# A change to a kernel

A Trainium2 kernel in raw Bass. Each change is traced through the code before it is run; then its result is given, and at the end why.

## The inputs

From the reference program:

~~~python
D_MODEL = 1024
BATCH = 1
SEQ = 256
DEPTH = 2
HEAD_DIM = 64
N_HEADS_A = D_MODEL // (2 * HEAD_DIM)
N_HEADS_B = D_MODEL // (2 * HEAD_DIM)
N_HEADS_C = D_MODEL // (2 * HEAD_DIM)
A_WIDTH = N_HEADS_A * HEAD_DIM
B_WIDTH = N_HEADS_B * HEAD_DIM
HYB_IN = 3 * A_WIDTH + 3 * B_WIDTH + N_HEADS_B
DIFF_QK = 2 * N_HEADS_C * HEAD_DIM
DIFF_V = N_HEADS_C * 2 * HEAD_DIM
D_FF = 2816
CONV_WIDTH = 3
ROPE_THETA = 10000.0
DILATED_PATTERNS = ((128, 1), (512, 4), (2048, 16))
BLOCK_Q = 128
NORM_EPS = 1e-6
SUBLN_EPS = 1e-5
N_EVEN = (DEPTH + 1) // 2
N_ODD = DEPTH // 2
CHUNK = 64
Q_BLOCK = 128
EPS = 1e-6
A_HEADS = 8
A_NOPE = 64
A_ROPE = 32
A_VDIM = 64
A_QLORA = 256
A_KVLORA = 128
B_HEADS = 4
B_DIM = 64
POOL_WINDOWS = (2, 4, 8, 16)
POOL_CH = 64
A_WIDTH_2 = A_HEADS * A_VDIM
B_WIDTH_2 = B_HEADS * B_DIM
C_WIDTH = len(POOL_WINDOWS) * POOL_CH
D_MIX = A_WIDTH_2 + B_WIDTH_2 + C_WIDTH
A_IN = A_QLORA + A_KVLORA + A_ROPE
B_IN = 3 * B_WIDTH_2
D_IN = A_IN + B_IN + C_WIDTH
def setup_inputs(seed=0):
    out = dict(first_inputs(seed))
    for name, value in second_inputs(seed + 1).items():
        if name != "x":
            out[name + "_2"] = value
    return out
def setup_inputs(seed=0):
    import zlib
    import numpy as np
    out = dict(_drawn_inputs(seed))
    spreads = {}
    factors = {'q_norm_g_2': 5.3,
     'kv_norm_g_2': 3.049,
     'final_g_2': 21.821,
     'pool_scale_2': 2.824,
     'b_group_2': 15.222}
    for name, (base, spread) in spreads.items():
        noise = np.random.default_rng([zlib.crc32(name.encode()), seed]).standard_normal(out[name].shape)
        drawn = base * np.exp(spread * noise) if base else spread * noise
        out[name] = __import__('jax').numpy.asarray(drawn.astype(out[name].dtype))
    for name, factor in factors.items():
        out[name] = (out[name] * factor).astype(out[name].dtype)
    return out
~~~

## The kernel

This version passes the check below. Parts that the changes do not touch are left out, as marked.

~~~python
import math
import numpy as np
import concourse.bass as bass
from concourse import mybir
from contextlib import ExitStack
F32 = mybir.dt.float32
F32R = mybir.dt.float32r
ALU = mybir.AluOpType
ACT = mybir.ActivationFunctionType
AX = mybir.AxisListType
P = 128
S = 256
NT = S // P
D = 1024
KT = D // P
HD = 64
DFF = 2816
FT = DFF // P
NFB = FT // 2
NE = 32
NG = 4
EG = NE // NG
DE = 256
LAYERS = 2
CH = 2048
RING = 3
AHEAD = 2
NEG = -1e30
EPS = 1e-6
# ... lines 30 to 33 left out
G0W, G1W, G2W = 416, 512, 512
C_FB = 0
C_HYB = 1
C_HYB_OUT = C_HYB + 12
C_FFN = [C_HYB_OUT + 4, 0]
C_DIFF = C_FFN[0] + 3 * NFB
C_DIFF_OUT = C_DIFF + 12
C_FFN[1] = C_DIFF_OUT + 4
C_LAYER = [C_FFN[1] + 3 * NFB, 0]
C_IN2, C_UQ, C_UKV, C_OUT2, C_ROUTER, C_MOE = 0, 6, 7, 8, 12, 13
C_PER_LAYER = C_MOE + 3 * NE
C_LAYER[1] = C_LAYER[0] + C_PER_LAYER
NCHUNK = C_LAYER[1] + C_PER_LAYER
def _columns(fields):
    at, out = 0, {}
    for name, n in fields:
        out[name] = (at, at + n)
        at += n
# ... lines 52 to 65 stand in the diff
def t_layer(l, j):
    return 6 + 4 * l + j
def build(nc, x, stream, small, const, fgain, out):
    es = ExitStack()
    with es:
        def sb(name, shape, dt=F32):
            return es.enter_context(nc.sbuf_tensor(name, shape, dt))
        def sem(name):
            return es.enter_context(nc.semaphore(name))
        raw = sb("raw", [P, RING, CH])
        wh = sb("w_high", [P, RING, CH], F32R)
        wl = sb("w_low", [P, RING, CH], F32R)
        h = sb("residual", [P, NT, D])
        tok = sb("tok", [P, NT, D])
        xh = sb("x_high", [P, KT, S], F32R)
        xl = sb("x_low", [P, KT, S], F32R)
# ... lines 82 to 103 left out
        gl = sb("hid_low", [P, 2, 2, S], F32R)
# ... lines 105 to 111 stand in the diff
        crs = sb("c_rstd", [P, 4])
        hss = sb("head_ssq", [P, 16])
        hrs = sb("head_rstd", [P, 16])
# ... lines 115 to 128 stand in the diff
        spread = spare_v[:, NT * NG * P:].rearrange("p (g t) -> p g t", g=NG)
        ys = kT[:, 0:4, :].rearrange("p a s -> p (a s)")
        x_over, hid_over = qT[:, 0:4, :].rearrange("p a s -> p (a s)").rearrange("p (k j) -> p k j", k=KT), qT[:, 4, :]
        chunk_over = tok[:, :, :].rearrange("p t d -> p (t d)")
        route_f = sb("route_values", [P, 32])
# ... lines 134 to 152 stand in the diff
        conv_init, conv_ready, silu_ready, hid_ready, g_high, g_low = map(sem, (
            "conv_init", "conv_ready", "silu_ready", "hid_ready", "hid_high_ready", "hid_low_ready"))
        m_silu, m_hid, m_tr, m_high, m_low = map(sem, (
            "expert_silu_ready", "expert_hid_ready", "expert_hid_transposed", "expert_high_ready", "expert_low_ready"))
        zero_ready = sem("zero_ready")
        goh_ready, place_done, pick_ready, spread_done, spread_ready, share_ready, comb_done, route_ready = map(sem, (
            "group_one_hot_ready", "places_done", "pick_ready", "spread_done", "spread_ready", "share_ready",
            "combine_done", "route_ready"))
        gx_done, gx_high, gx_low, ys_ready, sc_done, sc_read = map(sem, (
            "slots_gathered", "slots_high_ready", "slots_low_ready", "group_result_ready", "scatter_done", "scatter_added"))
        over_turn = [sem(f"overflow_turn{l}") for l in range(LAYERS)]
        over_in = [sem(f"overflow_chunk_in{l}") for l in range(LAYERS)]
        c_ssq_ready, c_rstd_ready, c_tok_ready, mla_group, mla_q_copied = map(sem, (
            "c_ssq_ready", "c_rstd_ready", "c_tok_ready", "mla_group_done", "mla_q_copied"))
        z_done, na_ready, ln_ready, sp_ready, cum_done, d_ready, a_ready, spv_done, so_done = map(sem, (
# ... lines 168 to 175 stand in the diff
            return con[:, lo + a:hi if b is None else lo + b]
        def ps(name, a=0, b=None):
            lo, hi = SMALL[name]
            return sml[:, lo + a:hi if b is None else lo + b]
        ident = cs("ident")
# ... lines 181 to 190 stand in the diff
                sync.dma_start(raw[:, u, :], stream[bass.ds(c, 1)].squeeze(0) if not isinstance(c, int) else stream[c])\
                    .then_inc(chunk_in[u], 16)
# ... lines 193 to 199 left out
        def _(pool):
            step = [0]
            def link(ins):
                step[0] += 1
                ins.then_inc(pool_step, 1)
                pool.wait_ge(pool_step, step[0])
# ... lines 206 to 220 stand in the diff
            rms()
            for l in range(LAYERS):
                rms()
                pool.wait_ge(c_ssq_ready, l + 1)
                link(nc.gpsimd.tensor_tensor(msq[:, 0:4], cssq[:, :], cs("inv_c"), ALU.mult))
                link(nc.gpsimd.tensor_scalar(msq[:, 4:8], msq[:, 0:4], 1.0, EPS, ALU.mult, ALU.add))
                nc.gpsimd.tensor_tensor(crs[:, :], msq[:, 4:8], cs("minus_half", 0, 4), ALU.pow).then_inc(c_rstd_ready, 1)
# ... lines 228 to 237 left out
        def _(act):
            step = [0]
            norm = [0]
            def link(ins):
                step[0] += 1
                ins.then_inc(act_step, 1)
                act.wait_ge(act_step, step[0])
            def split(c, off=0):
                if isinstance(off, int) and c + RING * off >= NCHUNK:
                    return
                u = c % RING
                act.wait_ge(chunk_in[u], (off + c // RING) * 16 + 16)
# ... lines 250 to 264 stand in the diff
                for b in range(T_BANKS[q]):
                    act.wait_ge(t_done, T_BASE[q] + b + 1)
                    for k in range(2 * b, min(2 * b + 2, nk)):
                        ins = nc.scalar.activation(dst[:, k, :], B[4 + b][:, (k % 2) * S:(k % 2) * S + S], ACT.Copy,
                                                   scale=gain(k))
# ... lines 270 to 292 left out
            def projections(c0, qk_first, attention):
                for g in range(6):
                    c = c0 + 2 * g
                    split(c + AHEAD)
                    if 1 <= g <= 4:
                        n = qk_first + g - 1
                        qkT_copy(n, (qT, kT)[(g - 1) % 2], 4 * ((g - 1) // 2))
                    split(c + 1 + AHEAD)
                    if g >= 4:
                        copy_v(c + 1, 2 * (g % 2), 512 * (g - 4))
            def plain(c0, n):
                for c in range(c0, c0 + n):
                    split(c + AHEAD)
# ... lines 306 to 343 left out
            def moe(l):
# ... lines 345 to 405 left out
                with act.If(act.value_load(route_i[0:1, 0:1], min_val=0, max_val=1)):
# ... lines 407 to 412 left out
                    nc.scalar.activation(comb[:, 0, :], B[7][:, 0:EG], ACT.Copy).then_inc(turn_is, 1)
                    with act.Fori(0, EG) as e:
# ... lines 415 to 417 left out
                        nc.scalar.activation(hid_over, B[6][:, 0:2 * P], ACT.Copy).then_inc(turn_is, 1)
                    act.wait_ge(turn_is, 3 + 7 * EG)
# ... lines 420 to 433 stand in the diff
            link(nc.scalar.activation(f_w[2], f_w[1], ACT.Exp))
            nc.scalar.activation(f_w[3], f_w[2], ACT.Ln, bias=1.0).then_inc(f_ln, 1)
# ... lines 436 to 444 stand in the diff
            act.wait_ge(lam_sum, 1)
            nc.scalar.activation(lamb[:, 2:4], lamb[:, 0:2], ACT.Exp).then_inc(lam_exp, 1)
# ... lines 447 to 455 stand in the diff
                c0 = C_LAYER[l]
                rms(5 + 2 * l)
                high(t_layer(l, 0), xh, lambda k: ps("norm1_g", l * KT + k, l * KT + k + 1), c0)
                plain(c0, 2)
                act.wait_ge(chunk_used, c0 + 2)
# ... lines 461 to 494 left out
                for s in range(4):
# ... lines 496 to 498 left out
                    nc.scalar.activation(sw[:, s % 2, :], sw[:, s % 2, :], ACT.Ln, bias=1.0).then_inc(ln_ready, 1)
                    act.wait_ge(d_ready, k + 1)
                    nc.scalar.activation(sd[:, s % 2, :], sd[:, s % 2, :], ACT.Exp).then_inc(a_ready, 1)
                act.wait_ge(pool_d, l + 1)
# ... lines 503 to 511 stand in the diff
                act.wait_ge(r_dif, l + 1)
                nc.scalar.activation(rw[:, 13, 0:2], rw[:, 12, 0:2], ACT.Exp).then_inc(r_exp2, 1)
# ... lines 514 to 516 left out
        def _(dve):
            step = [0]
            tt, ts, stt = nc.vector.tensor_tensor, nc.vector.tensor_scalar, nc.vector.scalar_tensor_tensor
            def link(ins):
                step[0] += 1
                ins.then_inc(dve_step, 1)
                dve.wait_ge(dve_step, step[0])
            def split(c, off=0):
                if isinstance(off, int) and c + RING * off >= NCHUNK:
                    return
                u = c % RING
                dve.wait_ge(w_high, off * RING + (c + 1))
                tt(wl[:, u, :], raw[:, u, :], wh[:, u, :].bitcast(F32), ALU.subtract).then_inc(w_low, 1)
            def plain(c0, n):
# ... lines 531 to 539 stand in the diff
                    dve.wait_ge(t_high, T_BASE[q] + b + 1)
                    for k in range(2 * b, min(2 * b + 2, nk)):
                        ins = stt(dst[:, k, :], B[4 + b][:, (k % 2) * S:(k % 2) * S + S], gain(k),
                                  hi[:, k, :].bitcast(F32), ALU.mult, ALU.subtract)
                    ins.then_inc(t_low, 1)
# ... lines 545 to 567 left out
            def attention(first, n, masks, scale, dv, diff, last):
# ... lines 569 to 600 left out
                for a in range(n):
                    if a + 2 < n:
                        scores(a + 2)
# ... lines 604 to 617 stand in the diff
                def tile(f, fi, u, buf):
                    w0 = sml[:, bass.ds(f + cw, 1)]
                    w1 = sml[:, bass.ds(f + (cw + FT), 1)]
                    dve.wait_ge(conv_init, fi + 1)
                    stt(conv[:, u, 1:S], B[4 + u][:, 0:S - 1], w1, conv[:, u, 1:S], ALU.mult, ALU.add)\
                        .then_inc(conv_ready, 1)
                    dve.wait_ge(conv_ready, fi * 2 + 1)
# ... lines 625 to 635 left out
                with dve.Fori(0, (NFB - 1) // 2) as i:
                    for j in range(2):
                        c = c0 + 2 + 3 * j
                        split(c + AHEAD, i * 2)
                        split(c + 1 + AHEAD, i * 2)
                        for u in range(2):
# ... lines 642 to 648 stand in the diff
                wide = lambda j, n: col(j).unsqueeze(2).broadcast_to([P, NT, n])
                io = lambda name, n: cs(name, 0, n).unsqueeze(1).broadcast_to([P, NT, n])
                def one_hot(src, best, eq, at, dst, n):
                    link(tt(A3(eq, n), src, wide(best, n), ALU.is_equal))
# ... lines 653 to 663 stand in the diff
                tt(A3(1, NG), g_log, wide(0, NG), ALU.subtract).then_inc(r_sub, 1)
                dve.wait_ge(place_done, l + 1)
                dve.wait_ge(goh_ready, l + 1)
                at = B[7][:, 128:140]
# ... lines 668 to 707 left out
            def moe(l):
# ... lines 709 to 762 left out
                with dve.If(dve.value_load(route_i[0:1, 0:1], min_val=0, max_val=1)):
# ... lines 764 to 772 left out
                    for half in range(2):
                        for t in range(NT):
                            cols = slice(half * 512, half * 512 + 512)
# ... lines 776 to 803 stand in the diff
            dve.wait_ge(f_ln, 1)
            dve.wait_ge(f_neg, 1)
            link(tt(f_w[5], f_w[4], f_w[3], ALU.add))
            link(nc.vector.memset(f_w[2], 1.0))
            nc.vector.tensor_tensor_scan(f_w[4], f_w[2], f_w[5], 0.0, ALU.mult, ALU.add)\
                .then_inc(negc_ready, 1)
            def projections(c0, qk_first, kinds):
                for g in range(6):
                    c = c0 + 2 * g
                    plain(c, 2)
                    if g < 4:
                        kinds(g, qk_first + g, c + 1, 2 * (g % 2))
# ... lines 816 to 820 left out
            def kinds1(g, n, c, banks):
                rope(n, c, banks, *(("cos_q", "sin_q"), ("cos_k", "sin_k"))[g % 2])
            projections(C_HYB, 0, kinds0)
# ... lines 824 to 833 stand in the diff
            dve.wait_ge(lam_exp, 1)
            link(tt(lamb[:, 5:6], lamb[:, 3:4], lamb[:, 2:3], ALU.subtract))
# ... lines 836 to 844 left out
            for t in range(NT):
# ... lines 846 to 855 stand in the diff
                c0 = C_LAYER[l]
# ... lines 857 to 909 left out
                for t in range(NT):
                    for r in range(2):
                        o, f = (w.rearrange("p (j r d) -> p j r d", j=2, r=2)[:, :, r, :]
                                for w in (tok[:, t, 768:1024], ps("pool_scale", l * 256, l * 256 + 256)))
# ... lines 914 to 923 stand in the diff
            gained(9, 2)
        @block.tensor
        def _(pe):
            mm = nc.tensor.matmul
            def product(o, ah, al, bh, bl, start, stop, **kw):
# ... lines 929 to 949 stand in the diff
                    for k in range(2 * b, min(2 * b + 2, nk)):
                        for t in range(NT):
                            at = (k % 2) * S + t * P
                            ins = nc.tensor.transpose(B[4 + b][:, at:at + P], src[:, t, k * P:(k + 1) * P], ident)
                    ins.then_inc(t_done, 1)
            def ready(q):
                pe.wait_ge(t_low, T_BASE[q + 1])
            def qk_transposes(n, width=P):
                for t in range(NT):
# ... lines 959 to 961 left out
                    for j in range(4):
# ... lines 963 to 976 stand in the diff
                def scores(a):
# ... lines 978 to 1006 left out
                for a in range(n):
                    if a + 2 < n:
                        scores(a + 2)
# ... lines 1010 to 1036 stand in the diff
                    pe.wait_ge(w_low, off * RING + (c + 1))
# ... lines 1038 to 1048 stand in the diff
                        c = c0 + 2 + 3 * j
                        for u in range(2):
                            up(i * 4 + (f0 + 2 + 2 * j + u), u, c + u, i * 2)
                        pe.wait_ge(g_low, i * 4 + (f0 + 2 * j + 2))
                        down(c + 2, i * 2, j, False)
                pe.wait_ge(g_low, f0 + FT)
                down(c0 + 3 * NFB - 1, 0, 0, True)
            def moe(l):
# ... lines 1057 to 1079 left out
                def up(e, c, off, g, between=None):
                    for j in range(2):
                        s = (c + j) % RING
                        pe.wait_ge(w_low, off * RING + (c + j + 1))
                        if j == 0 and e is not None:
                            pe.wait_ge(m_hid, e)
                        for kk in range(4):
                            k = 4 * j + kk
                            x_of = slice((g % 2) * P, (g % 2 + 1) * P)
                            ins = product(B[4][:, :], xh[:, k, x_of], xl[:, k, x_of],
                                          wh[:, s, kk * 512:(kk + 1) * 512], wl[:, s, kk * 512:(kk + 1) * 512],
                                          k == 0, k == KT - 1)
                        ins.then_inc(chunk_used, 1)
                        if j == 0 and between is not None:
                            between()
# ... lines 1095 to 1156 left out
                with pe.If(pe.value_load(route_i[0:1, 0:1], min_val=0, max_val=1)):
# ... lines 1158 to 1170 left out
                    with pe.Fori(0, EG) as e:
# ... lines 1172 to 1184 left out
                        for half in range(2):
                            for k in range(2):
                                lo = k * D + half * 512
# ... lines 1188 to 1191 left out
                    for half in range(2):
                        for t in range(NT):
# ... lines 1194 to 1216 stand in the diff
            pe.wait_ge(qkT_ready, 8)
            pe.wait_ge(negc_ready, 1)
# ... lines 1219 to 1249 stand in the diff
                    if j == 0:
                        transposes(t_layer(l, 1), c_tok, 2 * l + 2, 3, c_tok_ready)
# ... lines 1252 to 1254 left out
                pe.wait_ge(w_low, c0 + C_UQ + 1)
# ... lines 1256 to 1311 left out
                for g in range(4):
                    r = slice((g % 2) * HD, (g % 2 + 1) * HD)
                    lo = SMALL["pool_w"][0] + l * 2 * HD + (g // 2) * HD
                    for t in range(NT):
                        at = t * P + (g // 2) * HD
                        ins = mm(B[5 if g % 2 else 7][:, at:at + HD], dT[r, g // 2, t * P:(t + 1) * P],
# ... lines 1318 to 1336 stand in the diff
    f = np.float32
    con = np.zeros((P, CONST_N), f)
    def put(name, a):
        lo, hi = CONST[name]
        con[0:a.shape[0], lo:hi] = a.reshape(a.shape[0], hi - lo)
# ... lines 1342 to 1384 left out
    put("inv_c", np.tile(np.array([1 / 256, 1 / 128] * 2, f), (P, 1)))
# ... lines 1386 to 1390 left out
    def put(c, part):
        part = part.reshape(P, -1)
        out[c, :, 0:part.shape[1]] = part
    def columns(c, w, groups):
        for lo, hi in groups:
# ... lines 1396 to 1411 left out
        up, down = a["ffn_w_up"][l], a["ffn_w_down"][l]
# ... lines 1413 to 1417 left out
        c0 = C_LAYER[l]
# ... lines 1419 to 1431 left out
def _small(a):
    small = np.zeros((P, SMALL_N), np.float32)
    def put(name, part):
        lo, hi = SMALL[name]
        small[0:part.shape[0], lo:hi] = part.reshape(part.shape[0], hi - lo)
    def columns(w):
        return w.reshape(-1, P).T
    def rows(w):
        return np.broadcast_to(w.reshape(1, -1), (P, w.size))
# ... lines 1441 to 1444 left out
    put("c_g", columns(np.concatenate([a["q_norm_g_2"], a["kv_norm_g_2"]], axis=1)))
    put("subln", columns(a["diff_subln"]))
# ... lines 1447 to 1453 stand in the diff
    return small
# ... lines 1455 to 1469 left out
~~~

## The check

Each version is built for the chip and then run in the instruction-level simulator with its race detector on. The run must end, and the outputs must be finite and agree with the reference within bounds. A version can fail by a data race, a semaphore race, a deadlock, NaN or inf, wrong values, a read of memory that it has not written, or a refusal by the build. The simulator fills memory that was never written with NaN and refuses most reads of bytes that still belong to an earlier tile. The race detector takes semaphore waits and drains, with what follows from them, as order. Queue order serves between TensorE's matmuls and transposes, except in the row-tile case below; on another engine it does not order a compute instruction's write after an earlier compute instruction's read, whatever the distance. It also counts as data races, when nothing orders them, two engines on one PSUM bank and 32-partition quadrant, reads included; two matmuls from different row tiles of one tiling mode into one bank and quadrant; and two Pool instructions in which different Q7 cores both read or both write the same 16 partitions, the cores being counted from each operand's start partition. A wait on an engine's compute instruction covers its earlier compute instructions. Most reads of SBUF or PSUM bytes last written under another tensor's name are refused, padding included.

## Change 1, to the kernel above

~~~diff
--- before.py
+++ after.py
@@ -52,14 +52,16 @@
     return out, at
 SMALL, SMALL_N = _columns([
     ("attn_g", 2 * KT), ("ffn_g", 2 * KT), ("norm1_g", 2 * KT), ("norm2_g", 2 * KT), ("c_g", 2 * 3),
-    ("subln", 1), ("conv_b", 2 * FT), ("conv_w", 2 * 3 * FT), ("b_f", 1), ("router_b", 2 * (NG + NE)),
+    ("subln", 1), ("conv_b", 2 * FT), ("conv_w", 2 * 3 * FT), ("b_f", 1), ("router_b", 2),
     ("pool_scale", 2 * 256), ("lam", 4 * HD), ("pool_w", 2 * 2 * HD)])
 CONST, CONST_N = _columns([
-    ("ident", P), ("upper", P), ("ones", P), ("dilated", 384), ("causal", 384), ("chunked", 384),
+    ("ident", P), ("ones", P), ("minus_half", 16), ("upper", P), ("dilated", 384), ("causal", 384), ("chunked", 384),
     ("strict", 384), ("cos_q", NT * HD), ("sin_q", NT * HD), ("cos_k", NT * HD), ("sin_k", NT * HD),
     ("cos_m", NT * 32), ("sin_m", NT * 32), ("pool", 4 * 384), ("sel", 8 * P), ("iota", 8), ("iota64", 8),
-    ("minus_half", 16), ("inv_c", 4),
+    ("inv_c", 4),
     ("before", P), ("slot", P), ("chunk_of", 24)])
+CONST_HEAD = CONST["minus_half"][1]
+N_FB = KT * 8
 T_BANKS = [4, 4, 4, 4, 4, 4] + [4, 2, 4, 4] * LAYERS
 T_BASE = [sum(T_BANKS[:q]) for q in range(len(T_BANKS) + 1)]
 T_L0, T_L0O, T_F0, T_L1, T_L1O, T_F1 = range(6)
@@ -105,7 +107,7 @@
         sml = sb("small_sb", [P, SMALL_N])
         con = sb("const_sb", [P, CONST_N])
         fg = sb("final_gain", [P, D])
-        ssq = sb("ssq", [P, NT])
+        ssq = sb("ssq", [P, NT, 2])
         rstd = sb("rstd", [P, NT])
         msq = sb("msq", [P, 16])
         cssq = sb("c_ssq", [P, 4])
@@ -115,14 +117,13 @@
         gain_sub = sb("gain_sub", [P, 1])
         lamb = sb("lam", [P, 8])
         lamw = sb("lam_work", [P, HD])
-        f_tok = sb("forget_tok", [P, NT, 8])
         spare_c, spare_s = (a[0:8, :, :].rearrange("p t d -> p (t d)") for a in (c_tok, sm))
         f_w = [s[:, i * S:(i + 1) * S] for s, i in ((spare_c, 1), (spare_c, 2), (spare_s, 0), (spare_s, 1),
                                                     (spare_c, 0), (spare_s, 2))]
         spare_q = qk_tok[:, :, :].rearrange("p t d -> p (t d)")
         rw = spare_q[:, 0:384].rearrange("p (j n) -> p j n", j=24)
-        rl = spare_q[:, 384:384 + NT * (NG + NE)].rearrange("p (t n) -> p t n", t=NT)
         rbig = spare_q[:, 512:512 + NT * NE].rearrange("p (t n) -> p t n", t=NT)
+        rT = spare_q[0:NG + NE, 640:640 + S]
         comb = sb("combine", [P, NG, EG])
         spare_v = v[:, :, :].rearrange("p t d -> p (t d)")
         pick = spare_v[:, 0:NT * NG * P].rearrange("p (t g j) -> p t g j", t=NT, g=NG)
@@ -134,19 +135,18 @@
         route_i = sb("route_integers", [P, 32], mybir.dt.int32)
         zero = sb("zero", [P, 512], F32R)
         B = [es.enter_context(nc.psum_tensor(f"bank{i}", [P, 512], F32)) for i in range(8)]
-        x_in, const_in, small_in, fg_in, out_done = map(sem, ("x_in", "const_in", "small_in", "fg_in", "out_done"))
+        x_in, head_in, const_in, small_in, fg_in, out_done = map(sem, (
+            "x_in", "const_head_in", "const_in", "small_in", "fg_in", "out_done"))
         chunk_in = [sem(f"chunk_in{i}") for i in range(RING)]
         w_high, w_low, chunk_used = map(sem, ("w_high_ready", "w_low_ready", "chunk_used"))
         ssq_ready, rstd_ready, tok_ready = map(sem, ("ssq_ready", "rstd_ready", "tok_ready"))
         pool_step = sem("pool_step")
         t_done, t_high, t_low = map(sem, ("t_done", "t_high_ready", "t_low_ready"))
-        h_ready = sem("h_ready")
+        h_ready, bank_done = sem("h_ready"), sem("bank_done")
         dve_step, act_step = sem("dve_step"), sem("act_step")
         qk_tok_ready, qk_tr, qkT_ready, v_ready = map(sem, ("qk_tok_ready", "qk_transposed", "qkT_ready", "v_ready"))
         rope_ready = sem("rope_ready")
-        f_done, f_tok_ready, f_trans, f_z, f_neg, f_ln, negc_ready = map(sem, (
-            "forget_done", "forget_tok_ready", "forget_transposed", "forget_z_ready", "forget_neg_ready",
-            "forget_ln_ready", "neg_c_ready"))
+        f_z, f_neg, f_ln, negc_ready = map(sem, ("forget_z_ready", "forget_neg_ready", "forget_ln_ready", "neg_c_ready"))
         s_done, nm_ready, p_ready, p_tr, pT_ready, pv_done, o_done = map(sem, (
             "scores_done", "neg_max_ready", "probs_ready", "probs_transposed", "probsT_ready", "pv_done", "o_done"))
         hss_ready, hrs_ready, lam_sum, lam_exp = map(sem, ("head_ssq_ready", "head_rstd_ready", "lam_sum", "lam_exp"))
@@ -168,8 +168,8 @@
             "stick_z_done", "stick_na_ready", "stick_ln_ready", "stick_sp_ready", "stick_cum_done",
             "stick_d_ready", "stick_a_ready", "stick_pv_done", "stick_o_done"))
         pool_d, pool_dT, pool_y = map(sem, ("pool_d_done", "pool_dT_ready", "pool_y_done"))
-        r_done, r_sub, r_exp, r_dif, r_exp2, comb_ready = map(sem, (
-            "router_done", "router_sub_ready", "router_exp_ready", "router_dif_ready", "router_exp2_ready", "combine_ready"))
+        r_biased, r_done, r_sub, r_exp, r_dif, r_exp2, comb_ready = map(sem, (
+            "router_biased", "router_done", "router_sub_ready", "router_exp_ready", "router_dif_ready", "router_exp2_ready", "combine_ready"))
         block = es.enter_context(nc.Block())
         def cs(name, a=0, b=None):
             lo, hi = CONST[name]
@@ -181,10 +181,12 @@
         @block.sync
         def _(sync):
             sync.dma_start(h[:, :, :], x.rearrange("(t p) d -> p t d", p=P)).then_inc(x_in, 16)
-            sync.dma_start(con[:, :], const).then_inc(const_in, 16)
+            sync.dma_start(con[:, 0:CONST_HEAD], const[:, 0:CONST_HEAD]).then_inc(head_in, 16)
+            sync.dma_start(raw[:, C_FB, 0:N_FB], stream[C_FB][:, 0:N_FB]).then_inc(chunk_in[C_FB], 16)
             sync.dma_start(sml[:, :], small).then_inc(small_in, 16)
-            for c in range(RING):
+            for c in range(1, RING):
                 sync.dma_start(raw[:, c, :], stream[c]).then_inc(chunk_in[c], 16)
+            sync.dma_start(con[:, CONST_HEAD:], const[:, CONST_HEAD:]).then_inc(const_in, 16)
             sync.dma_start(fg[:, :], fgain[0]).then_inc(fg_in, 16)
             def load(c, u):
                 sync.wait_ge(w_low, c - RING + 1)
@@ -206,15 +208,19 @@
             def power(dst, src, n, scale, eps, ready):
                 link(nc.gpsimd.tensor_scalar(msq[:, 0:n], src, scale, eps, ALU.mult, ALU.add))
                 nc.gpsimd.tensor_tensor(dst, msq[:, 0:n], cs("minus_half", 0, n), ALU.pow).then_inc(ready, 1)
-            pool.wait_ge(const_in, 16)
-            norm = [0]
+            pool.wait_ge(head_in, 16)
+            tiles = [0]
             def rms():
-                pool.wait_ge(ssq_ready, 2 * norm[0] + 2)
-                norm[0] += 1
-                power(rstd[:, :], ssq[:, :], NT, 1.0 / D, EPS, rstd_ready)
+                for t in range(NT):
+                    tiles[0] += 1
+                    pool.wait_ge(ssq_ready, tiles[0])
+                    link(nc.gpsimd.tensor_scalar(msq[:, t:t + 1], ssq[:, t, 0:1], ssq[:, t, 1:2], EPS, ALU.add, ALU.add))
+                    nc.gpsimd.tensor_tensor(rstd[:, t:t + 1], msq[:, t:t + 1], cs("minus_half", 0, 1), ALU.pow)\
+                        .then_inc(rstd_ready, 1)
             rms()
             rms()
             rms()
+            pool.wait_ge(const_in, 16)
             pool.wait_ge(hss_ready, 1)
             power(hrs[:, :], hss[:, :], 16, 1.0 / P, SUB_EPS, hrs_ready)
             rms()
@@ -250,15 +256,19 @@
                 if c >= RING or not isinstance(off, int):
                     act.wait_ge(chunk_used, off * RING + (c - RING + 1))
                 nc.scalar.activation(wh[:, u, :], raw[:, u, :], ACT.Copy).then_inc(w_high, 1)
-            def rms(residual):
-                for t in range(NT):
-                    if residual:
-                        act.wait_ge(h_ready, 2 * (residual - 1) + t + 1)
-                    elif t == 0:
+            def rms(additions, by_half=False):
+                order = [(t, half) for half in range(2) for t in range(NT)] if by_half else \
+                    [(t, half) for t in range(NT) for half in range(2)]
+                for i, (t, half) in enumerate(order):
+                    if additions:
+                        act.wait_ge(h_ready, 4 * (additions - 1) + i + 1)
+                    elif i == 0:
                         act.wait_ge(x_in, 16)
-                    nc.scalar.activation(tok[:, t, :], h[:, t, :], ACT.Square,
-                                         accum_out=ssq[:, t:t + 1]).then_inc(ssq_ready, 1)
-                norm[0] += 1
+                    cols = slice(half * 512, half * 512 + 512)
+                    ins = nc.scalar.activation(tok[:, t, cols], h[:, t, cols], ACT.Square, scale=float(D) ** -0.5,
+                                               accum_out=ssq[:, t, half:half + 1])
+                    if half:
+                        ins.then_inc(ssq_ready, 1)
             def high(q, dst, gain, free):
                 act.wait_ge(chunk_used, free) if free else None
                 nk = dst.shape[1]
@@ -420,14 +430,14 @@
                     for half in range(2):
                         ins = nc.scalar.activation(ys[:, half * 512:(half + 1) * 512], B[half][:, :], ACT.Copy)
                     ins.then_inc(turn_is, 1)
-            split(0)
-            split(1)
             rms(0)
-            act.wait_ge(const_in, 16)
+            act.wait_ge(chunk_in[C_FB], 16)
+            nc.scalar.activation(wh[:, C_FB, 0:N_FB], raw[:, C_FB, 0:N_FB], ACT.Copy).then_inc(w_high, 1)
             act.wait_ge(small_in, 16)
             high(T_L0, xh, lambda k: ps("attn_g", k, k + 1), 0)
+            split(1)
             split(AHEAD)
-            act.wait_ge(f_trans, 1)
+            act.wait_ge(chunk_used, C_FB + 1)
             nc.scalar.activation(f_w[0], B[4][0:8, 0:S], ACT.Identity,
                                  bias=sml[0:8, SMALL["b_f"][0]:SMALL["b_f"][1]]).then_inc(f_z, 1)
             act.wait_ge(f_neg, 1)
@@ -436,9 +446,10 @@
             projections(C_HYB, 0, 0)
             softmaxes(0, 16, 1.0)
             high(T_L0O, xh, one, C_HYB_OUT)
-            plain(C_HYB_OUT, 4)
-            rms(1)
+            plain(C_HYB_OUT, 3)
+            rms(1, True)
             high(T_F0, xh, lambda k: ps("ffn_g", k, k + 1), C_FFN[0])
+            split(C_FFN[0] - 1 + AHEAD)
             glu(0)
             rms(2)
             high(T_L1, xh, lambda k: ps("attn_g", KT + k, KT + k + 1), C_DIFF)
@@ -447,9 +458,10 @@
             projections(C_DIFF, 4, 0)
             softmaxes(16, 16, 1.0)
             high(T_L1O, xh, lambda k: gain_sub[:, 0:1], C_DIFF_OUT)
-            plain(C_DIFF_OUT, 4)
-            rms(3)
+            plain(C_DIFF_OUT, 3)
+            rms(3, True)
             high(T_F1, xh, lambda k: ps("ffn_g", KT + k, KT + k + 1), C_FFN[1])
+            split(C_FFN[1] - 1 + AHEAD)
             glu(1)
             rms(4)
             for l in range(LAYERS):
@@ -503,9 +515,10 @@
                 nc.scalar.activation(dT[:, :, :], B[6][:, :].rearrange("p (a s) -> p a s", a=2), ACT.Copy)\
                     .then_inc(pool_dT, 1)
                 high(t_layer(l, 2), xh, one, c0 + C_OUT2)
-                plain(c0 + C_OUT2, 4)
-                rms(6 + 2 * l)
+                plain(c0 + C_OUT2, 3)
+                rms(6 + 2 * l, True)
                 high(t_layer(l, 3), xh, lambda k: ps("norm2_g", l * KT + k, l * KT + k + 1), c0 + C_ROUTER)
+                split(c0 + C_ROUTER - 1 + AHEAD)
                 plain(c0 + C_ROUTER, 1)
                 act.wait_ge(r_sub, l + 1)
                 nc.scalar.activation(rw[:, 2, 0:8], rw[:, 1, 0:8], ACT.Exp).then_inc(r_exp, 1)
@@ -531,9 +544,12 @@
                 for c in range(c0, c0 + n):
                     split(c + AHEAD)
             def normed(n):
-                dve.wait_ge(rstd_ready, n + 1)
-                for t in range(NT):
-                    ts(tok[:, t, :], h[:, t, :], rstd[:, t:t + 1], None, ALU.mult).then_inc(tok_ready, 1)
+                dve.wait_ge(rstd_ready, 2 * n + 1)
+                ts(tok[:, 0, :], h[:, 0, :], rstd[:, 0:1], None, ALU.mult).then_inc(tok_ready, 1)
+                dve.wait_ge(rstd_ready, 2 * n + 2)
+                for half in range(2):
+                    cols = slice(half * 512, half * 512 + 512)
+                    ts(tok[:, 1, cols], h[:, 1, cols], rstd[:, 1:2], None, ALU.mult).then_inc(tok_ready, 1)
             def low(q, dst, hi, gain):
                 nk = dst.shape[1]
                 for b in range(T_BANKS[q]):
@@ -604,14 +620,23 @@
                     if a + 1 < n:
                         probs(a + 1)
                     outputs(a)
-            def residual(c_of_half):
+            banks_read = [0]
+            def add_bank(t, half, c):
+                if c is None:
+                    banks_read[0] += 1
+                    dve.wait_ge(bank_done, banks_read[0])
+                else:
+                    dve.wait_ge(chunk_used, c + 1)
+                cols = slice(half * 512, half * 512 + 512)
+                tt(h[:, t, cols], h[:, t, cols], B[2 * half + t][:, :], ALU.add).then_inc(h_ready, 1)
+            def out_projection(c0):
+                split(c0 + AHEAD)
+                split(c0 + 1 + AHEAD)
                 for half in range(2):
-                    dve.wait_ge(chunk_used, c_of_half[half] + 1)
-                    for t in range(NT):
-                        cols = slice(half * 512, half * 512 + 512)
-                        ins = tt(h[:, t, cols], h[:, t, cols], B[2 * half + t][:, :], ALU.add)
-                        if half:
-                            ins.then_inc(h_ready, 1)
+                    add_bank(0, half, None)
+                    add_bank(1, half, c0 + 2 * half + 1)
+                    if half == 0:
+                        split(c0 + 2 + AHEAD)
             def glu(l):
                 c0 = C_FFN[l]
                 cw = SMALL["conv_w"][0] + l * 3 * FT
@@ -642,7 +667,9 @@
                             tile(i * 4 + (2 + 2 * j + u), i * 4 + (f0 + 2 + 2 * j + u), u, (1 + j) % 2)
                         split(c + 2 + AHEAD, i * 2)
                 plain(c0 + 3 * NFB - 1, 1)
-                residual([c0 + 3 * NFB - 1] * 2)
+                c = c0 + 3 * NFB - 1
+                for t, half in ((0, 0), (0, 1), (1, 0), (1, 1)):
+                    add_bank(t, half, c if t and half else None)
             def route(l):
                 A3 = lambda j, n: rw[:, j, 0:NT * n].rearrange("p (t e) -> p t e", t=NT)
                 col = lambda j: rw[:, j, 0:NT]
@@ -653,11 +680,12 @@
                     link(stt(A3(eq, n), A3(eq, n), -64.0, io("iota", n), ALU.mult, ALU.add))
                     link(nc.vector.tensor_reduce(col(at), A3(eq, n), AX.X, ALU.min))
                     return tt(A3(dst, n), io("iota64", n), wide(at, n), ALU.is_equal)
+                dve.wait_ge(chunk_used, C_LAYER[l] + C_ROUTER + 1)
+                n = NG + NE
+                bias = sml[0:n, SMALL["router_b"][0] + l:SMALL["router_b"][0] + l + 1]
+                ts(rT, B[7][0:n, 0:S], bias, None, ALU.add).then_inc(r_biased, 1)
                 dve.wait_ge(r_done, l + 1)
-                n = NG + NE
-                for t in range(NT):
-                    ins = tt(rl[:, t, :], B[7][:, t * n:(t + 1) * n], ps("router_b", l * n, l * n + n), ALU.add)
-                link(ins)
+                rl = B[7][:, S:S + NT * n].rearrange("p (t n) -> p t n", t=NT)
                 g_log = rl[:, :, 0:NG]
                 link(nc.vector.tensor_reduce(col(0), g_log, AX.X, ALU.max))
                 one_hot(g_log, 0, 3, 4, 5, NG).then_inc(goh_ready, 1)
@@ -776,28 +804,28 @@
                             ins = tt(h[:, t, cols], h[:, t, cols], B[((5, 7), (2, 3))[half][t]][:, :], ALU.add)
                     ins.then_inc(turn_is, 1)
                     dve.wait_ge(turn_is, 6 + 7 * EG)
-                nc.vector.engine_nop().then_inc(h_ready, 2)
+                nc.vector.engine_nop().then_inc(h_ready, 4)
             def gained(n, ready):
-                dve.wait_ge(rstd_ready, n + 1)
                 dve.wait_ge(fg_in, 16 * ready)
                 for t in range(NT):
-                    stt(h[:, t, :], h[:, t, :], rstd[:, t:t + 1], fg[:, :], ALU.mult, ALU.mult).then_inc(h_ready, 1)
+                    dve.wait_ge(rstd_ready, 2 * n + t + 1)
+                    stt(h[:, t, :], h[:, t, :], rstd[:, t:t + 1], fg[:, :], ALU.mult, ALU.mult).then_inc(h_ready, 2)
             nc.vector.memset(zero[:, :].bitcast(F32), 0.0).then_inc(zero_ready, 1)
-            split(0)
+            dve.wait_ge(x_in, 16)
+            normed(0)
+            dve.wait_ge(w_high, C_FB + 1)
+            tt(wl[:, C_FB, 0:N_FB], raw[:, C_FB, 0:N_FB], wh[:, C_FB, 0:N_FB].bitcast(F32), ALU.subtract).then_inc(w_low, 1)
+            dve.wait_ge(head_in, 16)
+            dve.wait_ge(small_in, 16)
+            low(T_L0, xl, xh, lambda k: ps("attn_g", k, k + 1))
             split(1)
-            dve.wait_ge(const_in, 16)
-            dve.wait_ge(small_in, 16)
-            dve.wait_ge(x_in, 16)
+            split(AHEAD)
             for j in range(2):
                 lo = SMALL["lam"][0] + 2 * j * HD
                 link(nc.vector.tensor_tensor_reduce(lamw[:, :], sml[:, lo:lo + HD], sml[:, lo + HD:lo + 2 * HD], 1.0, 0.0,
                                                     ALU.mult, ALU.add, lamb[:, j:j + 1]))
             ts(gain_sub[:, :], ps("subln"), 1.0 - LAM_INIT, None, ALU.mult).then_inc(lam_sum, 1)
-            normed(0)
-            low(T_L0, xl, xh, lambda k: ps("attn_g", k, k + 1))
-            split(AHEAD)
-            dve.wait_ge(f_done, 1)
-            nc.vector.tensor_copy(f_tok[:, :, :], B[5][:, 0:16].rearrange("p (t e) -> p t e", t=NT)).then_inc(f_tok_ready, 1)
+            dve.wait_ge(const_in, 16)
             dve.wait_ge(f_z, 1)
             stt(f_w[1], f_w[0], -1.0, f_w[0], ALU.mult, ALU.min).then_inc(f_neg, 1)
             link(ts(f_w[4], f_w[0], -1.0, 0.0, ALU.mult, ALU.max))
@@ -824,10 +852,10 @@
             attention(0, 16, lambda a: "dilated" if a < 8 else "causal", 1.0, HD, False, 0)
             nc.vector.engine_nop().then_inc(tok_ready, 2)
             low(T_L0O, xl, xh, one)
-            plain(C_HYB_OUT, 4)
-            residual([C_HYB_OUT + 1, C_HYB_OUT + 3])
+            out_projection(C_HYB_OUT)
             normed(1)
             low(T_F0, xl, xh, lambda k: ps("ffn_g", k, k + 1))
+            split(C_FFN[0] - 1 + AHEAD)
             glu(0)
             normed(2)
             low(T_L1, xl, xh, lambda k: ps("attn_g", KT + k, KT + k + 1))
@@ -846,10 +874,10 @@
                 o = tok[:, t, :].rearrange("p (a d) -> p a d", a=8)
                 tt(o, o, hrs[:, 8 * t:8 * t + 8].unsqueeze(2).broadcast_to([P, 8, P]), ALU.mult).then_inc(tok_ready, 1)
             low(T_L1O, xl, xh, lambda k: gain_sub[:, 0:1])
-            plain(C_DIFF_OUT, 4)
-            residual([C_DIFF_OUT + 1, C_DIFF_OUT + 3])
+            out_projection(C_DIFF_OUT)
             normed(3)
             low(T_F1, xl, xh, lambda k: ps("ffn_g", KT + k, KT + k + 1))
+            split(C_FFN[1] - 1 + AHEAD)
             glu(1)
             gained(4, 1)
             for l in range(LAYERS):
@@ -914,10 +942,10 @@
                         ins = tt(o, B[5 if r else 7][:, t * P:(t + 1) * P].rearrange("p (j d) -> p j d", j=2), f, ALU.mult)
                     ins.then_inc(tok_ready, 1)
                 low(t_layer(l, 2), xl, xh, one)
-                plain(c0 + C_OUT2, 4)
-                residual([c0 + C_OUT2 + 1, c0 + C_OUT2 + 3])
+                out_projection(c0 + C_OUT2)
                 normed(6 + 2 * l)
                 low(t_layer(l, 3), xl, xh, lambda k: ps("norm2_g", l * KT + k, l * KT + k + 1))
+                split(c0 + C_ROUTER - 1 + AHEAD)
                 plain(c0 + C_ROUTER, 1)
                 route(l)
                 moe(l)
@@ -929,21 +957,47 @@
                 mm(o, ah, bh, start=start, stop=False, **kw)
                 mm(o, ah, bl, start=False, stop=False, **kw)
                 return mm(o, al, bh, start=False, stop=stop, **kw)
-            def group(c0, n, banks, width, kt=4, k_all=KT, a=(xh, xl), at=0, off=0):
+            def group(c0, n, banks, width, q=None, done=None):
+                kt = KT // n
                 for j in range(n):
                     u = (c0 + j) % RING
-                    pe.wait_ge(w_low, off * RING + (c0 + j + 1))
+                    pe.wait_ge(w_low, c0 + j + 1)
                     for t in range(NT):
                         for kk in range(kt):
                             k = j * kt + kk
-                            ins = product(banks[t], a[0][:, k, t * P:(t + 1) * P], a[1][:, k, t * P:(t + 1) * P],
+                            if q is not None and t == 0 and k % 2 == 0:
+                                pe.wait_ge(t_low, T_BASE[q] + k // 2 + 1)
+                            ins = product(banks[t], xh[:, k, t * P:(t + 1) * P], xl[:, k, t * P:(t + 1) * P],
                                           wh[:, u, kk * width:(kk + 1) * width], wl[:, u, kk * width:(kk + 1) * width],
-                                          k == 0, k == n * kt - 1)
+                                          k == 0, k == KT - 1)
+                        if done is not None and j == n - 1 and t < NT - 1:
+                            ins.then_inc(done, 1)
                     ins.then_inc(chunk_used, 1)
                     yield j
+            def narrow(c, width, o):
+                u = c % RING
+                pe.wait_ge(w_low, c + 1)
+                for k in range(KT):
+                    lo = k * width
+                    ins = product(o[0:width, 0:S], wh[:, u, lo:lo + width], wl[:, u, lo:lo + width], xh[:, k, :], xl[:, k, :],
+                                  k == 0, k == KT - 1)
+                ins.then_inc(chunk_used, 1)
             def run(steps):
                 for _ in steps:
                     pass
+            def normed_transposes(q):
+                n = toks[0]
+                toks[0] += 3
+                pe.wait_ge(tok_ready, n + 1)
+                for t in range(NT):
+                    for b in range(T_BANKS[q]):
+                        if t and b % 2 == 0:
+                            pe.wait_ge(tok_ready, n + 2 + b // 2)
+                        for k in (2 * b, 2 * b + 1):
+                            at = (k % 2) * S + t * P
+                            ins = nc.tensor.transpose(B[4 + b][:, at:at + P], tok[:, t, k * P:(k + 1) * P], ident)
+                        if t:
+                            ins.then_inc(t_done, 1)
             def transposes(q, src, need, nk=KT, sem=None):
                 pe.wait_ge(tok_ready if sem is None else sem, need)
                 for b in range(T_BANKS[q]):
@@ -963,14 +1017,14 @@
                         ins = nc.tensor.transpose(B[6 + t][0:width, j * P:(j + 1) * P],
                                                   qk_tok[:, t, j * width:(j + 1) * width], ident)
                     ins.then_inc(qk_tr, 1)
-            def projections(c0, n0):
+            def projections(c0, n0, q):
                 for g in range(6):
                     if g in (2, 3):
                         pe.wait_ge(qk_tok_ready, 2 * (n0 + g - 2) + 2)
                     if g in (4, 5):
                         pe.wait_ge(qk_tok_ready, 2 * (n0 + g - 2) + 2)
                     b = 2 * (g % 2)
-                    for j in group(c0 + 2 * g, 2, [B[b][:, :], B[b + 1][:, :]], 512):
+                    for j in group(c0 + 2 * g, 2, [B[b][:, :], B[b + 1][:, :]], 512, q if g == 0 else None):
                         if j == 0 and 1 <= g <= 4:
                             qk_transposes(n0 + g - 1)
             def attention(first, n, operands, v_of, dv, forget=None):
@@ -1010,27 +1064,30 @@
                     if a + 1 < n:
                         turn(a + 1)
                     values(a)
-            def out_projection(c0):
+            def out_projection(c0, q):
                 for half in range(2):
-                    run(group(c0 + 2 * half, 2, [B[2 * half][:, :], B[2 * half + 1][:, :]], 512))
+                    run(group(c0 + 2 * half, 2, [B[2 * half][:, :], B[2 * half + 1][:, :]], 512, None if half else q,
+                              bank_done))
             def clear():
                 for i in range(4):
                     mm(B[i][:, :], zero[:, 0:P], zero[:, :], start=True, stop=False, skip_group_check=True)
             def down(c, off, buf, last):
                 u = c % RING
                 pe.wait_ge(w_low, off * RING + (c + 1))
-                for half in range(2):
-                    for t in range(NT):
+                for t in range(NT):
+                    for half in range(2):
                         for k in range(2):
                             lo = k * D + half * 512
                             ins = product(B[2 * half + t][:, :], gh[:, buf, k, t * P:(t + 1) * P],
                                           gl[:, buf, k, t * P:(t + 1) * P], wh[:, u, lo:lo + 512], wl[:, u, lo:lo + 512],
                                           False, last and k == 1, skip_group_check=True)
+                        if last and not (t and half):
+                            ins.then_inc(bank_done, 1)
                 ins.then_inc(chunk_used, 1)
             def glu(l):
                 c0 = C_FFN[l]
                 f0 = l * FT
-                def up(fi, u, c, off):
+                def up(fi, u, c, off, q=None):
                     if u is not None and (not isinstance(off, int) or c >= c0 + 2):
                         pe.wait_ge(hid_ready, fi - 1)
                     s = c % RING
@@ -1038,11 +1095,13 @@
                     for g in range(2):
                         for k in range(KT):
                             lo = k * 2 * P + g * P
+                            if q is not None and g == 0 and k % 2 == 0:
+                                pe.wait_ge(t_low, T_BASE[q] + k // 2 + 1)
                             ins = product(B[4 + u][:, g * S:(g + 1) * S], wh[:, s, lo:lo + P], wl[:, s, lo:lo + P],
                                           xh[:, k, :], xl[:, k, :], k == 0, k == KT - 1)
                     ins.then_inc(chunk_used, 1)
                 clear()
-                up(f0, 0, c0, 0)
+                up(f0, 0, c0, 0, (T_F0, T_F1)[l])
                 up(f0 + 1, 1, c0 + 1, 0)
                 with pe.Fori(0, (NFB - 1) // 2) as i:
                     for j in range(2):
@@ -1194,23 +1253,16 @@
                             ins = mm(B[((5, 7), (2, 3))[half][t]][:, :], spread[:, 0, t * P:(t + 1) * P],
                                      ys[:, half * 512:(half + 1) * 512], start=True, stop=True)
                     ins.then_inc(turn_is, 1)
-            pe.wait_ge(const_in, 16)
+            pe.wait_ge(head_in, 16)
             pe.wait_ge(zero_ready, 1)
             toks = [0]
             def tokens_ready():
                 toks[0] += 2
                 return toks[0]
-            transposes(T_L0, tok, tokens_ready())
+            normed_transposes(T_L0)
             ready(T_L0)
-            run(group(C_FB, 1, [B[5][:, 0:8], B[5][:, 8:16]], 8, kt=KT))
-            mm(B[5][:, 16:24], zero[:, 0:P], zero[:, 0:8], start=True, stop=True).then_inc(f_done, 1)
-            def forget_transposes():
-                pe.wait_ge(f_tok_ready, 1)
-                for t in range(NT):
-                    ins = nc.tensor.transpose(B[4][0:8, t * P:(t + 1) * P], f_tok[:, t, :], ident)
-                ins.then_inc(f_trans, 1)
-            forget_transposes()
-            projections(C_HYB, 0)
+            narrow(C_FB, 8, B[4])
+            projections(C_HYB, 0, None)
             def head_rows(a):
                 r = (a % 2) * HD
                 return qT[r:r + HD, a // 2, :], kT[r:r + HD, a // 2, :]
@@ -1219,31 +1271,26 @@
             pe.wait_ge(v_ready, 4)
             attention(0, 16, head_rows, lambda a, t: v[:, t, a * HD:(a + 1) * HD], HD,
                       lambda a: con[0:8, CONST["sel"][0] + (a - 8) * P:CONST["sel"][0] + (a - 7) * P] if a >= 8 else None)
+            pe.wait_ge(const_in, 16)
             transposes(T_L0O, tok, tokens_ready())
-            ready(T_L0O)
-            out_projection(C_HYB_OUT)
-            transposes(T_F0, tok, tokens_ready())
-            ready(T_F0)
+            out_projection(C_HYB_OUT, T_L0O)
+            normed_transposes(T_F0)
             glu(0)
-            transposes(T_L1, tok, tokens_ready())
-            ready(T_L1)
-            projections(C_DIFF, 4)
+            normed_transposes(T_L1)
+            projections(C_DIFF, 4, T_L1)
             pe.wait_ge(qkT_ready, 16)
             pe.wait_ge(v_ready, 8)
             attention(16, 16, head_rows, lambda a, t: v[:, t, (a // 2) * P:(a // 2 + 1) * P], P)
             transposes(T_L1O, tok, tokens_ready())
-            ready(T_L1O)
-            out_projection(C_DIFF_OUT)
-            transposes(T_F1, tok, tokens_ready())
-            ready(T_F1)
+            out_projection(C_DIFF_OUT, T_L1O)
+            normed_transposes(T_F1)
             glu(1)
             for l in range(LAYERS):
                 c0 = C_LAYER[l]
                 n = 8 + 5 * l
                 vr = 8 + 6 * l
-                transposes(t_layer(l, 0), tok, tokens_ready())
-                ready(t_layer(l, 0))
-                run(group(c0, 2, [B[0][:, 0:G0W], B[1][:, 0:G0W]], G0W))
+                normed_transposes(t_layer(l, 0))
+                run(group(c0, 2, [B[0][:, 0:G0W], B[1][:, 0:G0W]], G0W, t_layer(l, 0)))
                 run(group(c0 + 2, 2, [B[2][:, :], B[3][:, :]], G1W))
                 pe.wait_ge(c_tok_ready, 2 * l + 2)
                 for j in group(c0 + 4, 2, [B[0][:, :], B[1][:, :]], G2W):
@@ -1318,19 +1365,21 @@
                                  sml[r, lo:lo + HD], start=True, stop=True)
                 ins.then_inc(pool_y, 1)
                 transposes(t_layer(l, 2), tok, tokens_ready())
-                ready(t_layer(l, 2))
-                out_projection(c0 + C_OUT2)
-                transposes(t_layer(l, 3), tok, tokens_ready())
+                out_projection(c0 + C_OUT2, t_layer(l, 2))
+                normed_transposes(t_layer(l, 3))
                 ready(t_layer(l, 3))
-                w = NG + NE
-                run(group(c0 + C_ROUTER, 1, [B[7][:, 0:w], B[7][:, w:2 * w]], w, kt=KT))
-                mm(B[7][:, 100:108], zero[:, 0:P], zero[:, 0:8], start=True, stop=True).then_inc(r_done, 1)
+                n = NG + NE
+                narrow(c0 + C_ROUTER, n, B[7])
+                pe.wait_ge(r_biased, l + 1)
+                for t in range(NT):
+                    ins = nc.tensor.transpose(B[7][:, S + t * n:S + (t + 1) * n], rT[:, t * P:(t + 1) * P], ident[0:n, 0:n])
+                ins.then_inc(r_done, 1)
                 moe(l)
         @block.sync
         def _(sync):
-            sync.wait_ge(h_ready, 10)
+            sync.wait_ge(h_ready, 20)
             sync.dma_start(fg[:, :], fgain[1]).then_inc(fg_in, 16)
-            sync.wait_ge(h_ready, 20)
+            sync.wait_ge(h_ready, 40)
             sync.dma_start(out.rearrange("(t p) d -> p t d", p=P), h[:, :, :]).then_inc(out_done, 16)
             sync.wait_ge(out_done, 16)
 def _constants():
@@ -1447,7 +1496,7 @@
     put("conv_b", columns(a["ffn_conv_b"]))
     put("conv_w", columns(a["ffn_conv_w"]))
     put("b_f", a["hyb_b_f"].reshape(-1, 1))
-    put("router_b", rows(np.concatenate([a["b_group_2"], a["b_expert_2"]], axis=1)))
+    put("router_b", np.concatenate([a["b_group_2"], a["b_expert_2"]], axis=1).T)
     put("pool_scale", rows(a["pool_scale_2"]))
     put("lam", rows(a["diff_lambda"]))
     put("pool_w", a["pool_w_2"].reshape(2, 2, 2, HD, HD).transpose(2, 3, 0, 1, 4).reshape(P, -1))
~~~

### Trace

1. Hunks in order.
- Layout: `router_b` shrinks to 2 columns. `CONST` is reordered so that `ident`, `ones`, `minus_half` form the head, `CONST_HEAD` = 128+128+16 = 272. `N_FB` = 64.
- `ssq` becomes [P, NT, 2]. `f_tok` and `rl` go. New `rT` = `spare_q[0:36, 640:896]`.
- Semaphores: new `head_in`, `bank_done`, `r_biased`; removed `f_done`, `f_tok_ready`, `f_trans`.
- Sync: the constant load is split into head and tail; chunk 0 loads only 64 columns.
- Pool: `rms` runs per tile; the `const_in` wait comes after three norms.
- Act: `rms` squares by halves with scale; chunk 0 gets a narrow split; the fourth split of each out projection moves behind `high`; the forget read waits on `chunk_used`.
- Vector: `normed` gives 3 increments; `add_bank` and `out_projection` replace `residual`; `route` reads B[7] directly; `h_ready` counts double.
- Tensor: `group` waits per bank on `t_low`; new `narrow` and `normed_transposes`; `down` is reordered; router transposes go into B[7]; the `const_in` wait moves behind the first attention.
- Sync tail: 20 and 40. Host: `router_b` is transposed.

2. Constant tail against its first readers. The tail DMA writes `con[:, 272:]`, holding `upper`, masks, rope tables and `sel`.
- Vector has `dve.wait_ge(const_in, 16)` before `f_z`, ahead of rope and masks.
- Tensor reads `sel` in the first attention, before its own `pe.wait_ge(const_in, 16)`. Is that read ordered? It follows `pe.wait_ge(negc_ready, 1)`, and `negc_ready` comes from the scan that Vector issues after its `const_in` wait. That chain closes it.
- Pool's first three norms read only `minus_half`, columns 256 to 272, behind `head_in`.
- Act no longer waits on `const_in`. Its later work sits behind `f_neg`, which Vector also raises after that wait.

3. Chunk 0. The DMA writes `raw[:, 0, 0:64]`; Act copies and Vector subtracts exactly 0:64; `narrow(C_FB, 8, B[4])` reads `lo` = 0..56 plus 8. No unwritten byte is read. Counts stay: `chunk_in[0]` 16, `w_high` 1, `w_low` 1, `chunk_used` 1. Chunk 3 reloads the slot behind `w_low` ≥ 1.

4. Forget gate. `narrow` writes B[4][0:8, 0:256] after `ready(T_L0)`, which is `t_low` ≥ 4 and covers Vector's reads and, through `t_high`, Act's. Act reads it behind `chunk_used` ≥ 1. Features lie on partitions and the bias `b_f` is per partition, which matches. Projection group 0 writes B[0], B[1], so no bank is shared.

5. Norm arithmetic. Square of x·D^-0.5 sums to Σx²/D over each half. Pool forms (ssq0 + ssq1) + EPS and raises it to −0.5, the same value as before. All Pool operands start at partition 0, and `link` orders the pair. `ssq_ready` and `rstd_ready` rise 2 per norm; `normed(n)` waits 2n+1 and 2n+2; `gained` waits 2n+t+1. In both square orders the half-1 instruction of tile t follows half 0 of tile t, and a wait on it covers the earlier one.

6. `tok` between Act's squares and `normed`. In by-half order the squares are (0,0), (1,0), (0,1), (1,1). `rstd_ready` 2n+1 follows (0,1), covering both writes to tile 0; tile 1 waits for (1,1). In `normed_transposes`, t=1, b=0 waits n+2 (columns 0:512, k 0..3) and b=2 waits n+3. `t_done` rises four times. Totals: `toks` adds 3 for a normed stage and 2 for the others, as Vector increments.

7. `h_ready` totals. Each out projection 4, each `glu` 4, `gained` 2+2, `moe` 4. After `gained(4, 1)`: 4·5 = 20. After two layers of 8 and the last `gained`: 20+16+4 = 40. `rms(1, True)` waits 1..4 for order (0,0), (1,0), (0,1), (1,1), which is the `add_bank` order of `out_projection`. `rms(2)` waits 5..8 for (0,0), (0,1), (1,0), (1,1), the order in `glu`. `rms(5)` waits 17..20 with increments of 2, so 17 and 18 are met by tile 0 alone. `rms(7)` waits 25..28 on one increment of 4. Could different increments meet these? All come from Vector in sequence, so each value has one first crossing.

8. `bank_done`. Out projection at c0=13: half 0, j=1, t=0 gives 1, then `chunk_used` 15; half 1 gives 2, then 17. Vector waits 1, `c+1` = 15, 2, 17. The last `down` gives 3, 4, 5 for banks 0, 2, 1 and `chunk_used` for bank 3; Vector reads 0, 2, 1, 3. While Vector reads B[0], Tensor writes B[1], a different bank. `down` inside the `Fori` has `last` False and adds nothing; whether the omitted `moe` lines call it with `last` True is not printed.

9. Split order, for deadlock. Vector at c0=13 splits 15, 16, adds half 0, then splits 17. Act's split of 15 needs `chunk_used` 13, already given; 16 needs 14, given by chunk 13; 17 needs 15. Tensor's chunks 15 and 16 need `w_low` 16 and 17, raised before the first `add_bank`. Split 18 follows `high(T_F0)`, whose own wait is `chunk_used` 17. `up` on chunk 17 needs `w_low` 18, given earlier. No cycle forms, and both engines split in rising order.

10. `glu` start without `ready`. Does `clear()` overwrite B[0..3] before Vector's adds finish? It follows `normed_transposes`, which waited `tok_ready` from `normed`, issued after all four adds. The first `up` writes B[4] at k=0 behind `t_low` base+1, which covers the reads of B[4]. It writes B[4] while Vector reads B[5..7], separate banks. The second `up` writes B[5] after the wait on base+4 at k=6. Those writes are therefore ordered.

11. Transposes into B[4..7] in `normed_transposes` start at tile 0, behind the first `tok_ready`, which follows Vector's earlier reads of those banks. Tile-0 and tile-1 writes finish on bank b before `t_done` for b, so Act never shares a bank with Tensor there.

12. Router, values. `narrow` writes B[7][0:36, 0:256] after `ready`. Vector adds the bias column `sml[0:36, router_b+l]`; the host array (2, 36) transposed is (36, 2), which fits. `rT` occupies 640:896, clear of `rw` 0:384 and `rbig` 512:576; the width of `qk_tok` is not printed. Each transpose takes [36, 128] with `ident[0:36, 0:36]` into columns 256:292 and 292:328, fp32, behind `r_biased`.

13. Router, bank sharing. `rl` now lives in B[7], and Tensor also writes B[7][:, 128:140] for the places. Vector's order:
- `tensor_reduce(col(0), g_log, ...)` reads B[7];
- `one_hot(g_log, ...)` reads B[7] in its first linked line and ends with `.then_inc(goh_ready, 1)`;
- lines left out;
- `tt(A3(1, NG), g_log, wide(0, NG), ALU.subtract).then_inc(r_sub, 1)` reads B[7] again;
- only then `dve.wait_ge(place_done, l + 1)` and `at = B[7][:, 128:140]`.

The places are PSUM results, signalled by `place_done`, and a matmul likely produces them from the group one-hot. The Tensor lines are left out, but `goh_ready` exists to release a consumer on another engine. The `r_sub` read comes after the `goh_ready` increment and before the `place_done` wait, so no printed wait puts it before or after that write. `r_sub` is consumed by Act only in the printed lines. Previously `g_log` was SBUF and Vector had left B[7] before `goh_ready`. The Trainium skill, "PSUM — Partial Sum Buffer", states that two engines on one bank and quadrant collide even at disjoint columns; columns 256:328 and 128:140 share bank 7 on all four quadrants. The expert-logit reads of `rl` after `place_done` are ordered against the places.

14. Weighing. Counts, layouts and the early chains close in steps 2 to 12. The exposed point is step 13: a Vector read of B[7] between `goh_ready` and `place_done`, unordered on every schedule if Tensor's place matmuls are released by `goh_ready` alone. An omitted Tensor wait on `r_sub`, or a release in the omitted Vector lines, could close it, so some chance of a pass remains. The forecast is a PSUM bank conflict on B[7] in `route(0)`.

Verdict before the run: it fails with a data race (chance of passing: 35 in 100).

### Result

The version failed with a data race.

~~~text
PsumBankConflict: PSUM bank conflict (core 0): PE WRITE(bank7) and the earlier DVE READ(bank7) both use PSUM bank 7, partitions 0-31, and nothing orders them: the earlier instruction is DVE instruction #872 and engine PE is only synchronized with DVE instructions through #871.
Prior Instruction I-4182 : DVE TensorTensor out=[dt.float32@qk_tok_set+16:[[1024, 128], [1, 8]]] in=[dt.float32@bank7_set+256:[[512, 128], [36, 2], [1, 4]], dt.float32@qk_tok_set:[[1024, 128], [1, 2], [0, 4]]] op=AluOpType.subtract  update:S[router_sub_ready]++1
Current Instruction I-8145 :  PE Matmult wait:S[group_one_hot_ready]>=1 out=[dt.float32@bank7_set+128:[[512, 128], [1, 4]]] in=[dt.float32@qk_tok_set+80:[[1024, 128], [1, 4]], dt.float32@const_sb_set+5156:[[5436, 128], [1, 128]]] start_tensor_calc=True stop_tensor_calc=True tile_size=(128, 128) tile_position=(0, 0) 
~~~

## Trying a fix

Step 13 found this: DVE #872 is the `r_sub` subtract on bank 7; the PE matmul into columns 128:132 waits only `group_one_hot_ready`, covering DVE through #871. The subtract needs only `col(0)`, so issuing it before `one_hot` puts it under the existing increment, with `rl` kept in PSUM.

~~~diff
--- before.py
+++ after.py
@@ -689,6 +689,6 @@
                 g_log = rl[:, :, 0:NG]
                 link(nc.vector.tensor_reduce(col(0), g_log, AX.X, ALU.max))
+                tt(A3(1, NG), g_log, wide(0, NG), ALU.subtract).then_inc(r_sub, 1)
                 one_hot(g_log, 0, 3, 4, 5, NG).then_inc(goh_ready, 1)
-                tt(A3(1, NG), g_log, wide(0, NG), ALU.subtract).then_inc(r_sub, 1)
                 dve.wait_ge(place_done, l + 1)
                 dve.wait_ge(goh_ready, l + 1)
~~~

The linked reduce completes `col(0)` before the subtract, and the wait on `goh_ready` then covers every group-logit read. Rows 1 and 2 of `rw` are disjoint from rows 3 to 5 used by `one_hot`, so Act's earlier start is harmless, and no count changes. The remaining risk is in left-out lines: expert-logit reads of bank 7 after `place_done` may meet a later Tensor write. A pass is somewhat more likely than not. Chance of passing: 69 in 100.

The patched version passed the check.

The run confirms the order. The patch cures the fault: the group-logit reads all precede the `goh_ready` increment, and `rl` stays in bank 7. It gives up one small overlap, as the place matmul is now released after the subtract instead of beside it. The left-out expert-logit reads feared in the forecast raised nothing in this run, though their lines are not printed; the patched version was not run on a chip.

## Why change 1 failed

The rule comes from the Trainium skill, "PSUM — Partial Sum Buffer": two engines must not use one bank and quadrant at once, even at disjoint columns. In the passing kernel the subtract stood in the same place, but `rl` lay in SBUF, and the linked bias add had finished reading B[7] before `goh_ready`.

A chip would be harmed when the two overlap: the skill reports error 1004 and mostly wrong data for the colliding reader.

The trace in hindsight. Step 13 decided it. It rested on left-out Tensor lines, and the message confirms that inference, which also settles step 14's doubt about a Tensor wait on `r_sub`. One item of step 13 is false: it lists left-out lines between the `goh_ready` increment and the `r_sub` subtract, but the diff hunk ends at `one_hot(g_log, 0, 3, 4, 5, NG).then_inc(goh_ready, 1)` (line 663 of the kernel) and the subtract is the next line. Step 14's release in omitted Vector lines therefore had no place between the two.

Step 8 (`down` calls inside `moe`) and steps 10 and 11 (earlier readers of B[4..7]) leaned partly on left-out lines; the patched version passes the check with those parts unchanged. Step 12's open width is settled: the message shows `qk_tok` rows of 1024, so `rT` at 640:896 fits.

To carry over. When a change drops a PSUM-to-SBUF copy and lets later instructions read the bank directly, list every read of the new view and check each against the semaphore that releases the next matmul into that bank. A read issued after that increment, with no other wait to order it, can collide with a matmul that writes the same quadrant of the bank, even at disjoint columns.
